# A change to a kernel

A Trainium2 kernel in Tile for eight cores. Each change is traced through the code before it is run; then its result is given, and at the end why.

## The inputs

From the reference program:

~~~python
D_MODEL = 1024
BATCH = 1
SEQ = 2048
DEPTH = 1
GRID_W = 64
CTX_LEN = 256
D_MIX = D_MODEL
D_ATTN = D_MIX // 2
D_POOL = D_MIX - D_ATTN
MLA_HEADS = 4
QK_NOPE_DIM = 128
QK_ROPE_DIM = 64
QK_HEAD_DIM = QK_NOPE_DIM + QK_ROPE_DIM
V_HEAD_DIM = D_ATTN // MLA_HEADS
Q_LORA_RANK = 256
KV_LORA_RANK = 128
ROPE_AXIS_DIM = QK_ROPE_DIM // 2
ROPE_BASE = 10000.0
POOL_WINDOWS = (2, 4, 8, 16)
POOL_GROUPS = len(POOL_WINDOWS)
POOL_GROUP_DIM = D_POOL // POOL_GROUPS
Q_BLOCK = 128
NORM_EPS = 1e-6
OFF_CQ = 0
OFF_CKV = OFF_CQ + Q_LORA_RANK
OFF_KR = OFF_CKV + KV_LORA_RANK
OFF_GA = OFF_KR + QK_ROPE_DIM
OFF_PIN = OFF_GA + D_ATTN
OFF_GP = OFF_PIN + D_POOL
D_IN_PROJ = OFF_GP + D_POOL
kernel_name = "hymba_mla_pool_adaln_prefix"
_drawn_inputs = setup_float32
def setup_float32(seed: int = 0) -> dict:
    key = jax.random.key(0)
    ks = jax.random.split(key, 20)
    f32 = jnp.float32
    nrm = lambda k, shape, s: jax.random.normal(k, shape, f32) * s
    return {
        "x": nrm(ks[0], (BATCH, SEQ, D_MODEL), 1.0),
        "c": nrm(ks[1], (BATCH, D_MODEL), 1.0),
        "ctx": nrm(ks[2], (BATCH, CTX_LEN, D_MODEL), 1.0),
        "c_ctx": nrm(ks[3], (D_MODEL,), 1.0),
        "w_mod": nrm(ks[4], (DEPTH, D_MODEL, 3 * D_MODEL), 0.5 * D_MODEL ** -0.5),
        "b_mod": nrm(ks[5], (DEPTH, 3 * D_MODEL), 0.02),
        "norm_g": 1.0 + nrm(ks[6], (DEPTH, D_MODEL), 0.1),
        "w_in": nrm(ks[7], (DEPTH, D_MODEL, D_IN_PROJ), D_MODEL ** -0.5),
        "q_lora_g": 1.0 + nrm(ks[8], (DEPTH, Q_LORA_RANK), 0.1),
        "w_uq": nrm(ks[9], (DEPTH, Q_LORA_RANK, MLA_HEADS * QK_HEAD_DIM), Q_LORA_RANK ** -0.5),
        "kv_lora_g": 1.0 + nrm(ks[10], (DEPTH, KV_LORA_RANK), 0.1),
        "w_ukv": nrm(ks[11], (DEPTH, KV_LORA_RANK, MLA_HEADS * (QK_NOPE_DIM + V_HEAD_DIM)), KV_LORA_RANK ** -0.5),
        "q_norm_g": 1.0 + nrm(ks[12], (DEPTH, QK_HEAD_DIM), 0.1),
        "k_norm_g": 1.0 + nrm(ks[13], (DEPTH, QK_HEAD_DIM), 0.1),
        "w_pool": nrm(ks[14], (DEPTH, POOL_GROUPS, POOL_GROUP_DIM, POOL_GROUP_DIM), POOL_GROUP_DIM ** -0.5),
        "pool_scale": 1.0 + nrm(ks[15], (DEPTH, D_POOL), 0.1),
        "w_out": nrm(ks[16], (DEPTH, D_MIX, D_MODEL), D_MIX ** -0.5),
    }
def setup_float32(seed=0):
    import zlib
    import numpy as np
    out = dict(_drawn_inputs(seed))
    spreads = {}
    factors = {'ctx': 8.0,
     'c_ctx': 8.0,
     'b_mod': 5.518,
     'norm_g': 2.944,
     'q_lora_g': 8.0,
     'w_uq': 4.885,
     'kv_lora_g': 8.0,
     'q_norm_g': 8.0,
     'k_norm_g': 8.0,
     'pool_scale': 4.402}
    for name, (base, spread) in spreads.items():
        noise = np.random.default_rng([zlib.crc32(name.encode()), seed]).standard_normal(out[name].shape)
        drawn = base * np.exp(spread * noise) if base else spread * noise
        out[name] = __import__('jax').numpy.asarray(drawn.astype(out[name].dtype))
    for name, factor in factors.items():
        out[name] = (out[name] * factor).astype(out[name].dtype)
    return out
def setup_inputs():
    return {k: jnp.asarray(v).astype(jnp.bfloat16) for k, v in setup_float32(0).items()}
~~~

## The kernel

This version passes the check below. Parts that the changes do not touch are left out, as marked.

~~~python
import contextlib
import numpy as np
import concourse.bass as bass
from concourse import mybir
from concourse.libnrt import (
    PhysicalAddress,
    get_dma_mask_from_physical,
    logical_to_physical_core_id,
)
AF = mybir.ActivationFunctionType
ALU = mybir.AluOpType
F32 = mybir.dt.float32
F16 = mybir.dt.float16
BF16 = mybir.dt.bfloat16
AX = mybir.AxisListType
# ... lines 16 to 22 left out
EPS = 1e-6
SCALE = 192.0 ** -0.5
# ... lines 25 to 36 left out
def _rope_table():
# ... lines 38 to 41 left out
    ang = np.concatenate([ar, ar, ac, ac], axis=-1)
    sign = np.concatenate([-np.ones(16), np.ones(16)] * 2).astype(np.float32)
    cs = np.concatenate([np.cos(ang), np.sin(ang) * sign], axis=-1).astype(np.float32)
# ... lines 45 to 59 left out
def _edge_table():
    tab = np.ones((8, 64), np.float32)
    t = np.arange(2048)
    for g, w in enumerate((2, 4, 8, 16)):
# ... lines 64 to 69 left out
def _route(arm, rank):
    phys = logical_to_physical_core_id(arm.logical - arm.logical % 8 + rank, arm.node_id_4)
    pa = PhysicalAddress.from_phys(phys, node_id=arm.node_id_4)
    return pa.pnc, pa.rid, get_dma_mask_from_physical(arm.pa.phys, phys)
def _bcast(ap, axis, n):
    a = ap.unsqueeze(axis)
    shape = list(a.shape)
    shape[axis] = n
    return a.broadcast_to(shape)
def kernel(tc, ins, outs):
    nc = tc.nc
    out = outs[0][0]
    x_d, ctx_d = ins["x"][0], ins["ctx"][0]
    w_in_d = ins["w_in"][0].rearrange("(k p) n -> p k n", p=128)
    w_out_d = ins["w_out"][0].rearrange("(k p) n -> p k n", p=128)
    w_mod_d = ins["w_mod"][0].rearrange("(p k) n -> p k n", p=128)
    const_d = nc.inline_tensor(_const_table(), name="const_tab")
# ... lines 87 to 92 stand in the diff
        sm = top.enter_context(tc.sbuf_pool(name="small", bufs=4))
        mg = cst.tile([128, 8, 6], F32, name="mg")
        kn_g = cst.tile([128, 8, 256], F16, name="kn_g")
        kr_g = cst.tile([128, 8, 256], F16, name="kr_g")
        kx_g = cst.tile([128, 8, 2, 32], F16, name="kx_g")
        q_g = cst.tile([128, 8, 2, 128], F16, name="q_g")
        v_g = cst.tile([128, 16, 129], F16, name="v_g")
# ... lines 100 to 113 stand in the diff
        def P1(name, dt=F32):
            return pp.tile([128, 512 if dt == F32 else 1024], dt, tag="p1", bufs=8, name=name)
        ccv = pro.tile([128, 2, 8], BF16, name="ccv")
        wmod = pro.tile([128, 8, 384], BF16, name="wmod")
        xt = cst.tile([128, 2, 1024], BF16, name="xt")
        con = cst.tile([128, 3, 128], F16, name="con")
        xe = pro.tile([32, 1024], BF16, name="xe")
        bm = pro.tile([1, 384], BF16, name="bm")
        NV = 19
        vec = pro.tile([NV, 128], BF16, name="vec")
        V_NG, V_QL, V_KL, V_PS, V_QN, V_KN, V_QR, V_KR = 0, 8, 10, 11, 15, 16, 17, 18
        wlat = pro.tile([128, 8, 448], BF16, name="wlat")
        wukv = pro.tile([128, 1024], BF16, name="wukv")
        wuq = pro.tile([128, 2, 768], BF16, name="wuq")
        rope = pro.tile([128, 288], F32, name="rope")
        edge = cst.tile([128, 64], F32, name="edge")
        wgate = cst.tile([128, 3, 8, 512], BF16, name="wgate")
        wpool = cst.tile([128, 4, 128], BF16, name="wpool")
        wout = cst.tile([128, 8, 1024], BF16, name="wout")
        def vrow(eng, at, n, src):
            eng.dma_start(out=vec[at : at + n, :], in_=src.rearrange("o (n f) -> (o n) f", f=128))
# ... lines 135 to 141 stand in the diff
        nc.sync.dma_start(out=con[:], in_=const_d[:, :, :])
        nc.gpsimd.dma_start(out=bm[:], in_=ins["b_mod"][0:1, :])
        vrow(nc.gpsimd, V_NG, 8, ins["norm_g"][0:1, :])
        vrow(nc.gpsimd, V_QL, 2, ins["q_lora_g"][0:1, :])
        vrow(nc.gpsimd, V_KL, 1, ins["kv_lora_g"][0:1, :])
        vrow(nc.gpsimd, V_PS, 4, ins["pool_scale"][0:1, :])
        for n_at, r_at, nm_ in ((V_QN, V_QR, "q_norm_g"), (V_KN, V_KR, "k_norm_g")):
            vrow(nc.gpsimd, n_at, 1, ins[nm_][0:1, 0:128])
            nc.sync.dma_start(
                out=vec[r_at : r_at + 1, :].rearrange("p (s d) -> p s d", s=2),
                in_=ins[nm_][0:1, 128:192].unsqueeze(1).broadcast_to([1, 2, 64]),
            )
        ident, jsum, psw = con[:, 0, :], con[:, 1, :], con[:, 2, :]
        ones = cst.tile([128, 512], BF16, name="ones")
# ... lines 156 to 159 left out
        epsc = cst.tile([128, 2], F32, name="epsc")
        nc.vector.memset(epsc[:, 0:1], EPS)
        nc.vector.memset(epsc[:, 1:2], EPS * EPS)
        sqkv = pro.tile([128, 384], BF16, name="sqkv")
        nc.vector.memset(sqkv[:, 288:384], 1.0)
        def warm(n):
# ... lines 166 to 184 stand in the diff
        nc.vector.reciprocal(ec[:], ec[:])
        sc = pro.tile([128, 8, 2], F16, name="sc")
# ... lines 187 to 192 stand in the diff
                nc.tensor.matmul(
                    pm[:, 2 * j : 2 * j + 2], lhsT=wmod[:, k, 128 * j : 128 * j + 128], rhs=sc[:, k, :], start=(k == 0), stop=False
                )
            nc.tensor.matmul(
                pm[:, 2 * j : 2 * j + 2], lhsT=bm[:, 128 * j : 128 * j + 128], rhs=ones[0:1, 0:2], start=False, stop=True
# ... lines 198 to 235 stand in the diff
        nc.tensor.transpose(pv[:, 0:NV], vec[:], identb[:])
        cols = cst.tile([128, NV], F32, name="cols")
        nc.vector.tensor_copy(cols[:], pv[:, 0:NV])
        amul = pro.tile([128, 8, 2], F32, name="amul")
# ... lines 240 to 273 stand in the diff
                    lhsT=wlat[:, k, 128 * j : 128 * j + 128],
                    rhs=hT[:, k, 0:256],
# ... lines 276 to 329 stand in the diff
        for g in range(2):
            nc.tensor.matmul(
                ssk[g][:], lhsT=one, rhs=sqk[:, 2 * g : 2 * g + 2, :].rearrange("p h c -> p (h c)"), start=True, stop=True
# ... lines 333 to 341 stand in the diff
        kx_s = pro.tile([128, 4, 2, 2, 32], F16, name="kx_s")
        krm = pro.tile([128, 288], F32, name="krm")
        groups = [
            (slice(0, 2), slice(0, 256), ssk[0][:]),
            (slice(2, 4), slice(0, 256), ssk[1][:]),
            (slice(0, 4), slice(256, 288), sskc),
        ]
        for i, (hs, csl, ss) in enumerate(groups):
            nh = hs.stop - hs.start
            dst = ak[:, hs, csl]
            nc.vector.scalar_tensor_tensor(
                dst, ss.rearrange("p (h c) -> p h c", h=nh), 1.0 / 192, _bcast(zz[:, csl], 1, nh), op0=ALU.mult, op1=ALU.add
# ... lines 354 to 366 stand in the diff
                lst[g] = P1("q")
                for h in (2 * g, 2 * g + 1):
                    o = 256 * (h % 2)
                    for j in range(2):
                        nc.tensor.matmul(
                            lst[g][:, o : o + 256], lhsT=wsel(j, h), rhs=latq[:, j, :], start=(j == 0), stop=(j == 1)
                        )
                nc.scalar.activation(dst[:, 2 * g : 2 * g + 2, :].rearrange("p h c -> p (h c)"), lst[g][:], AF.Square)
        for g in range(2):
            hs = slice(2 * g, 2 * g + 2)
# ... lines 377 to 384 stand in the diff
        nc.vector.tensor_copy(kx_s[:, :, 1], kx_s[:, :, 0])
        n = 0
        for dst, src in (
            (kn_g[:], kn_s[:].rearrange("p h t c -> p (h t) c")),
            (kr_g[:], kr_s[:].rearrange("p h t c -> p (h t) c")),
            (kx_g[:].rearrange("p r z c -> p r (z c)"), kx_s[:].rearrange("p h t z c -> p (h t) (z c)")),
        ):
            n += cc.remote_dma_broadcast_einops(dst, src, remote_sem=s_k, rearrange="R p S c -> S p R c")
# ... lines 393 to 399 stand in the diff
        qsv = q_s[:].rearrange("p (h t) z (m e) -> p h t z m e", t=2, e=2)
        for g in range(2):
            ssq[g] = P1("ssq")
            hs = slice(2 * g, 2 * g + 2)
            for j in range(2):
                nc.tensor.matmul(ssq[g][:], lhsT=one, rhs=_bcast(sqq[:, j, :], 1, 2), start=(j == 0), stop=False)
            nc.tensor.matmul(ssq[g][:], lhsT=one, rhs=sqn[:, hs, :].rearrange("p h c -> p (h c)"), start=False, stop=False)
            nc.tensor.matmul(ssq[g][:], lhsT=half[:], rhs=sqr[:, hs, :].rearrange("p h c -> p (h c)"), start=False, stop=True)
            av = aq[:, hs, :].rearrange("p h c -> p (h c)")
            nc.scalar.activation(av, ssq[g][:], AF.Ln, scale=1.0 / 192, bias=epsc[:, 1:2])
            nc.scalar.activation(av, av, AF.Exp, scale=-0.5)
            nc.gpsimd.tensor_tensor(csa[:, hs, :], aq[:, hs, :], _bcast(csq[:], 1, 2), op=ALU.mult)
        def perm(ap, t):
            return ap.rearrange("p (h m t e) -> p h m t e", h=2, t=2, e=2)[:, :, :, t, :]
        for g in range(2):
            hs = slice(2 * g, 2 * g + 2)
            av = aq[:, hs, :].rearrange("p h c -> p (h c)")
            cv = csa[:, hs, :].rearrange("p h c -> p (h c)")
            for t in range(2):
                nc.vector.scalar_tensor_tensor(
                    qsv[:, hs, t, 0], perm(qn[g][:], t), gqk[:], perm(av, t), op0=ALU.mult, op1=ALU.mult
                )
            for t in range(2):
                nc.vector.tensor_tensor(qsv[:, hs, t, 1], perm(qr[g][:], t), perm(cv, t), op=ALU.mult)
# ... lines 424 to 433 left out
        nc.vector.memset(vc_s[:, :, :, 128:129], 1.0)
        rv = pro.tile([128, 3], F32, name="rv")
# ... lines 436 to 442 stand in the diff
            nc.tensor.matmul(pvv[:n_, :], lhsT=latkv[:, 128 * t : 128 * t + n_], rhs=wv, start=True, stop=True)
            src = pvv[:n_, :].rearrange("p (h d) -> p h d", h=4)
            d0, d1 = (v_s[:, :, 0, t, 0:128], v_s[:, :, 1, t, 0:128]) if t < 2 else (vc_s[:, :, 0, 0:128], vc_s[:, :, 1, 0:128])
            nc.scalar.activation(d0, src, AF.Copy, scale=rv[:n_, t : t + 1])
# ... lines 447 to 458 left out
        pin = cst.tile([128, 4, 272], F16, name="pin")
        pe_s = cst.tile([128, 4, 16], F16, name="pe_s")
        def feat(j, f, dst):
            for k in range(8):
                nc.tensor.matmul(
                    dst, lhsT=wgate[:, j, k, 128 * f : 128 * f + 128], rhs=hT[:, k, 0:256], start=(k == 0), stop=(k == 7)
                )
        for f2 in range(2):
            ph = P1("ph")
            for f in range(2):
                feat(1, 2 * f2 + f, ph[:, 256 * f : 256 * f + 256])
            nc.scalar.copy(pin[:, 2 * f2 : 2 * f2 + 2, 8:264], ph[:].rearrange("p (f c) -> p f c", f=2))
# ... lines 471 to 479 left out
        nc.sync.dma_start(out=pin[:, :, 0:8], in_=pev[:, bass.ds(pid, 1), :, 8:16].rearrange("p o f c -> p (o f) c"))
        nc.sync.dma_start(out=pin[:, :, 264:272], in_=pev[:, bass.ds(pid + 2, 1), :, 0:8].rearrange("p o f c -> p (o f) c"))
        for w in (wgate[0:1, 0, 0, 0:1], wpool[0:1, 0, 0:1], wout[0:1, 0, 0:1], wout[0:1, 4, 0:1]):
            nc.gpsimd.tensor_copy(w, v_g[0:1, 0, 0:1])
        nc.sync.dma_start(out=wpool[:], in_=ins["w_pool"][0].rearrange("g c d -> c g d"))
        bulk_gate(0)
        nc.sync.dma_start(out=wout[:, 0:4, :], in_=w_out_d[:, 0:4, :])
        nc.sync.dma_start(out=wout[:, 4:8, :], in_=w_out_d[:, 4:8, :])
        grow = cst.tile([128, 1024], F32, name="grow")
        gcol = pro.tile([128, 8], F16, name="gcol")
        nc.vector.tensor_copy(gcol[:], mod[:, 16:24, 0])
        for hf in range(2):
            pgr = P1("pgr")
            for k in range(4):
                nc.tensor.matmul(
                    pgr[:, 128 * k : 128 * k + 128],
                    lhsT=gcol[:, 4 * hf + k : 4 * hf + k + 1].broadcast_to([128, 128]),
                    rhs=ident,
                    start=True,
                    stop=True,
                )
# ... lines 501 to 511 stand in the diff
        def spread(a):
            for z in range(2):
# ... lines 514 to 517 left out
                        for i in range(2):
                            nc.gpsimd.tensor_copy(q1v[:, z, i, b], qgv[:, z, b, 1, :, :, 2 * i : 2 * i + 2])
# ... lines 520 to 526 stand in the diff
            if pc == 0:
                return q_u[0][:, z, 2 * jj : 2 * jj + 2, :].rearrange("p r c -> p (r c)")
            return q_u[1][:, z, pc - 1, 4 * jj : 4 * jj + 4, :].rearrange("p r c -> p (r c)")
        sS, nmt, pS, tS, pTS, poS = {}, {}, {}, {}, {}, {}
        def qk(g):
            ti, u = divmod(g, 3)
            pc, jj = TILES[ti]
            if u == 0:
                nmt[ti] = sm.tile([128, 3], F32, name="nmt")
            s = sS[g] = pa_.tile([128, 1024], F32, tag="s", bufs=2, name="s")
            for c0, cn in ((0, 512), (512, 256)):
                k0 = 768 * u + c0
                for z, kf in ((0, knf), (1, krf)):
                    rhs = kf[:, k0 : k0 + cn] if k0 < 2048 else kx_g[:, :, z, :]
                    nc.tensor.matmul(s[:, c0 : c0 + cn], lhsT=qtile(pc, jj, z), rhs=rhs, start=(z == 0), stop=(z == 1))
# ... lines 542 to 552 stand in the diff
            for j in range(6):
                nc.tensor.transpose(tp[:, 128 * j : 128 * j + 128], p[:, 128 * j : 128 * j + 128], ident)
            pT = pTS[g] = wk.tile([128, 768], F16, name="pT")
# ... lines 556 to 559 left out
        def pv_mm(g):
            ti, u = divmod(g, 3)
            if u == 0:
                poS[ti] = pa_.tile([128, 512], F32, tag="o", bufs=2, name="po")
            pT = pTS.pop(g)
            for j in range(6):
                kt = 6 * u + j
                rhs = v_g[:, kt, :] if kt < 16 else vx_g[:, kt - 16, :]
                nc.tensor.matmul(
                    poS[ti][:, 129 * u : 129 * u + 129], lhsT=pT[:, 128 * j : 128 * j + 128], rhs=rhs, start=(j == 0), stop=(j == 5)
                )
        onS = {}
        def combine(ti):
            po = poS.pop(ti)
            pov = po[:, 0:387].rearrange("p (u d) -> p u d", u=3)
            nm = nmt.pop(ti)
            nmin = sm.tile([128, 1], F32, name="nmin")
            nc.vector.tensor_reduce(nmin[:], nm[:], axis=AX.X, op=ALU.min)
            w = sm.tile([128, 3], F32, name="w")
            nc.scalar.activation(w[:], nm[:], AF.Exp, scale=-1.0, bias=nmin[:])
            lw = sm.tile([128, 3], F32, name="lw")
            nc.vector.tensor_tensor(lw[:], pov[:, :, 128], w[:], op=ALU.mult)
            rt = sm.tile([128, 1], F32, name="rt")
            nc.vector.tensor_reduce(rt[:], lw[:], axis=AX.X, op=ALU.add)
            nc.vector.reciprocal(rt[:], rt[:])
            nc.vector.tensor_scalar(w[:], w[:], rt[:], None, op0=ALU.mult)
# ... lines 586 to 609 stand in the diff
                for k in range(8):
                    ff = 2 * f2 + f
                    nc.tensor.matmul(
                        pg[:, 256 * f : 256 * f + 256],
                        lhsT=wgate[:, j, k, 128 * ff : 128 * ff + 128],
                        rhs=hT[:, k, 0:256],
                        start=(k == 0),
                        stop=(k == 7),
# ... lines 618 to 633 stand in the diff
                cur, width, step = pin[:, g, :], 272, 1
                while step < w:
                    width -= step
                    nx = wk.tile([128, 272], F32, name="win")
                    nc.gpsimd.tensor_tensor(nx[:, 0:width], cur[:, 0:width], cur[:, step : step + width], op=ALU.add)
# ... lines 639 to 641 left out
                for e0, c0 in ((0, 0), (8, 248)):
                    sl = slice(o + c0, o + c0 + 8)
                    nc.gpsimd.tensor_tensor(cur[:, sl], cur[:, sl], edge[:, e0 + 16 * g : e0 + 16 * g + 8], op=ALU.mult)
                nc.gpsimd.tensor_scalar(cur[:, o : o + 256], cur[:, o : o + 256], 1.0 / w, None, op0=ALU.mult)
                nc.gpsimd.tensor_tensor(pooled[:, g, :], cur[:, o : o + 256], pin[:, g, 8:264], op=ALU.subtract)
        def fold(ks):
            for k in ks:
                nc.gpsimd.tensor_tensor(wg[:, k, :], wout[:, k, :], grow[:], op=ALU.mult)
        def pool_mix():
            for g2 in range(2):
                py = FB("py")
                for g in range(2):
                    nc.tensor.matmul(
                        py[:, 256 * g : 256 * g + 256], lhsT=wpool[:, 2 * g2 + g, :], rhs=pooled[:, 2 * g2 + g, :], start=True, stop=True
                    )
                for g in range(2):
                    gg = 2 * g2 + g
                    nc.vector.scalar_tensor_tensor(
                        brp[:, gg, :],
                        py[:, 256 * g : 256 * g + 256],
                        cols[:, V_PS + gg : V_PS + gg + 1],
                        sg[:, 1, gg, :],
# ... lines 664 to 666 left out
                yield
        def rows_base(a, hf):
            pb = FB("pb")
            sl = slice(512 * hf, 512 * hf + 512)
            for g in range(4):
                nc.tensor.matmul(
                    pb[:], lhsT=brp[:, g, 128 * a : 128 * a + 128], rhs=wout[:, 4 + g, sl], start=(g == 0), stop=(g == 3)
                )
                if g == 1:
                    yield
            nc.vector.tensor_tensor(base[:, a, sl], pb[:], grow[:, sl], op=ALU.mult)
            nc.gpsimd.tensor_tensor(base[:, a, sl], base[:, a, sl], xt[:, a, sl], op=ALU.add)
            yield
# ... lines 680 to 683 left out
        yo = at.tile([128, 2, 1024], BF16, name="yo")
        bra = at.tile([128, 2, 4, 128], F16, name="bra")
        def send_o(pc):
            n = cc.remote_dma_broadcast_einops(o_g[pc][:], o_s[pc][:], remote_sem=s_o[pc], rearrange="R p S c -> S p R c")
            cc.wait_inc(s_o[pc], n, acquire=[o_g[pc][:]])
        def mult_o(pc):
            a, ih = PIECES[pc]
            p0, p1 = (0, 128) if pc == 0 else (64 * ih, 64 * ih + 64)
            if pc == 0:
                bv = bra[:, 0].rearrange("p h (i t c) -> p t h i c", i=2, t=2)
                ov = o_g[0][:].rearrange("p (h t) (i c) -> p t h i c", t=2, i=2)
                sv = sg[:, 0, :, 0:128].rearrange("p h (i t c) -> p t h i c", i=2, t=2)
                for t in range(2):
                    nc.vector.tensor_tensor(bv[:, t], ov[:, t], sv[:, t], op=ALU.mult)
            else:
                nc.vector.tensor_tensor(
                    bra[:, 1, :, p0:p1],
                    o_g[pc][:].rearrange("p (h t) c -> p h (t c)", t=2),
                    sg[:, 0, :, 128 + p0 : 128 + p1],
                    op=ALU.mult,
                )
        def project(pc):
            a, ih = PIECES[pc]
            p0, p1 = (0, 128) if pc == 0 else (64 * ih, 64 * ih + 64)
            for hf in range(2):
                py_ = FB("py_") if pc < 2 or hf else pa_.tile([128, 512], F32, tag="o", bufs=2, name="py_")
                sl = slice(512 * hf, 512 * hf + 512)
                for h in range(4):
                    nc.tensor.matmul(py_[0:p1, :], lhsT=bra[:, a, h, 0:p1], rhs=wg[:, h, sl], start=(h == 0), stop=(h == 3))
                    if h == 1 and pc < 2:
                        yield
                nc.vector.tensor_tensor(yo[p0:p1, a, sl], py_[p0:p1, :], base[p0:p1, a, sl], op=ALU.add)
                if pc < 2:
                    yield
# ... lines 718 to 724 stand in the diff
                    routing_id=rid,
                    dma_engine_mask=mask,
                )
            for arm in tc.SwitchCoreId([POOL, SP], n=128):
# ... lines 729 to 746 stand in the diff
        late = []
        spread(0)
# ... lines 749 to 751 left out
        softmax(1)
        windows()
# ... lines 754 to 781 stand in the diff
            pass
        for it in late:
            for _ in it:
                pass
        combine(7)
# ... lines 787 to 789 left out
        for _ in project(2):
            pass
~~~

## The check

Each version is built for the chip and then run in the instruction-level simulator with its race detector on. The run must end, and the outputs must be finite and agree with the reference within bounds. A version can fail by a data race, a semaphore race, a deadlock, NaN or inf, wrong values, a read of memory that it has not written, or a refusal by the build. The simulator fills memory that was never written with NaN and refuses most reads of bytes that still belong to an earlier tile. Tile gives a tile its slot at its first write; tiles of one tag take their slots in the order in which the code first writes them, while other ready work may be reordered; a deadlock over slots is found when the kernel is built.

## Change 1, to the kernel above

~~~diff
--- before.py
+++ after.py
@@ -87,6 +87,7 @@
     rope_d = nc.inline_tensor(_rope_table(), name="rope_tab")
     edge_d = nc.inline_tensor(_edge_table(), name="edge_tab")
     vctx_d = nc.dram_tensor("vctx_land", [8, 32, 129], F16)
+    yg_d = nc.dram_tensor("rows_land", [2, 8, 128, 1024], BF16)
     nc.scalar.preload_act_table_set("natural_log_exp_and_others")
     with contextlib.ExitStack() as top:
         cst = top.enter_context(tc.sbuf_pool(name="const", bufs=1))
@@ -100,14 +101,16 @@
         vx_g = cst.tile([128, 2, 129], F16, name="vx_g")
         pe_g = cst.tile([128, 10, 64], F16, name="pe_g")
         o_g = [cst.tile([128, 8, w], F16, name=f"o_g{i}") for i, w in enumerate((64, 32, 32))]
-        yg = [cst.tile([128, 8, 1024], BF16, name=f"yg{a}") for a in range(2)]
-        ygp = [yg[0][:], yg[1][0:64], yg[1][64:128]]
+        ygp = [yg_d[0], yg_d[1, :, 0:64], yg_d[1, :, 64:128]]
         land = [mg[:], kn_g[:], kr_g[:], kx_g[:], q_g[:], v_g[:], vctx_d[:, :, :], pe_g[:, 1:9, :]]
-        land += [o[:] for o in o_g] + [y[:] for y in yg]
+        land += [o[:] for o in o_g] + [yg_d[:, :, :, :]]
         cc = top.enter_context(tc.collective(replica_groups=GROUPS, shared_outs=land, sems=11))
         s_mod, s_k, s_q, s_v, s_pe = cc.sems[0:5]
         s_o, s_y = cc.sems[5:8], cc.sems[8:11]
         top.enter_context(tc.manual_schedule(engines={PE, ACT, DVE, POOL}))
+        q_u = [cst.tile([128, 2, 8, 64], F16, name="q_u0"), cst.tile([128, 2, 2, 8, 32], F16, name="q_u1")]
+        o_s = [cst.tile([128, 8, w], F16, name=f"o_s{i}") for i, w in enumerate((64, 32, 32))]
+        wk = top.enter_context(tc.sbuf_pool(name="work", bufs=3))
         pro_st = contextlib.ExitStack()
         pro = pro_st.enter_context(tc.sbuf_pool(name="pro", bufs=1))
         pp = pro_st.enter_context(tc.psum_pool(name="psum0", bufs=1))
@@ -135,7 +138,7 @@
         nc.scalar.dma_start(out=wmod[:, 0:4, :], in_=w_mod_d[:, 0:4, :])
         nc.scalar.dma_start(out=wmod[:, 4:8, :], in_=w_mod_d[:, 4:8, :])
         nc.sync.dma_start(out=ccv[:, 0, :], in_=ins["c"][0, :].rearrange("(p k) -> p k", p=128))
-        nc.sync.dma_start(out=ccv[:, 1, :], in_=ins["c_ctx"][:].rearrange("(p k) -> p k", p=128))
+        nc.gpsimd.dma_start(out=ccv[:, 1, :], in_=ins["c_ctx"][:].rearrange("(p k) -> p k", p=128))
         nc.sync.dma_start(out=xt[:, 0, :], in_=x_d[0:128, :])
         nc.sync.dma_start(out=xt[:, 1, :], in_=x_d[128:256, :])
         nc.sync.dma_start(out=xe[:], in_=ctx_d[:, :])
@@ -166,19 +169,9 @@
             pw = P1("pw")
             for _ in range(n):
                 nc.tensor.matmul(pw[:], lhsT=one, rhs=ones[:], start=True, stop=True)
-        nc.vector.tensor_copy(wlat[0:1, 0, 0:1], wmod[0:1, 4, 0:1])
-        nc.sync.dma_start(out=wlat[:, :, 128:448], in_=w_in_d[:, :, 128:448])
-        nc.sync.dma_start(out=wlat[:, :, 0:128], in_=w_in_d[:, :, 0:128])
-        nc.sync.dma_start(out=wukv[:], in_=ins["w_ukv"][0])
-        pid = nc.sync.partition_id()
-        nc.sync.dma_start(out=rope[:], in_=rope_d[bass.ds(pid, 1), :, :].rearrange("o p c -> (o p) c"))
-        nc.sync.dma_start(out=wuq[:], in_=ins["w_uq"][0].rearrange("(k p) n -> p k n", p=128))
-        nc.sync.dma_start(out=edge[:], in_=edge_d[bass.ds(pid, 1), :].broadcast_to([128, 64]))
         def bulk_gate(j):
             nc.sync.dma_start(out=wgate[:, j], in_=w_in_d[:, :, O_GA + 512 * j : O_GA + 512 * j + 512])
-        bulk_gate(1)
-        bulk_gate(2)
-        warm(5)
+        warm(8)
         ec = pro.tile([128, 16], F32, name="ec")
         nc.scalar.activation(ec[:], ccv[:].rearrange("p c k -> p (c k)"), AF.Exp, scale=-1.0)
         nc.vector.tensor_scalar(ec[:], ec[:], 1.0, None, op0=ALU.add)
@@ -187,6 +180,8 @@
         nc.vector.tensor_tensor(
             sc[:].rearrange("p k c -> p c k"), ec[:].rearrange("p (c k) -> p c k", c=2), ccv[:], op=ALU.mult
         )
+        nc.vector.tensor_copy(wlat[0:1, 0, 128:129], sc[0:1, 0, 0:1])
+        nc.sync.dma_start(out=wlat[:, :, 128:448], in_=w_in_d[:, :, 128:448])
         pm = P1("pm")
         for j in range(3):
             for k in range(8):
@@ -198,38 +193,45 @@
             )
         m = pro.tile([128, 6], F32, name="m")
         nc.vector.tensor_copy(m[:], pm[:, 0:6])
+        nc.vector.tensor_copy(wlat[0:1, 0, 0:1], m[0:1, 0:1])
+        nc.sync.dma_start(out=wlat[:, :, 0:128], in_=w_in_d[:, :, 0:128])
+        nc.sync.dma_start(out=wukv[:], in_=ins["w_ukv"][0])
+        pid = nc.sync.partition_id()
+        nc.sync.dma_start(out=rope[:], in_=rope_d[bass.ds(pid, 1), :, :].rearrange("o p c -> (o p) c"))
+        nc.sync.dma_start(out=wuq[:], in_=ins["w_uq"][0].rearrange("(k p) n -> p k n", p=128))
+        nc.sync.dma_start(out=edge[:], in_=edge_d[bass.ds(pid, 1), :].broadcast_to([128, 64]))
+        bulk_gate(1)
+        bulk_gate(2)
         n = cc.remote_dma_broadcast_einops(mg[:], m[:], remote_sem=s_mod, repeat="R p f -> S p R f")
         cc.wait_inc(s_mod, n, acquire=[mg[:]])
         mod = mg[:].rearrange("p r (j c) -> p (r j) c", c=2)
         xn = pro.tile([128, 2, 1024], F16, name="xn")
         xen = pro.tile([32, 1024], F16, name="xen")
-        junk = pro.tile([128, 2, 1024], BF16, name="junk")
         ssx = pro.tile([128, 3], F32, name="ssx")
         rx = pro.tile([128, 3], F32, name="rx")
         def rstd(j, n_):
             nc.scalar.activation(rx[:n_, j : j + 1], ssx[:n_, j : j + 1], AF.Ln, scale=1.0 / 1024, bias=epsc[:n_, 0:1])
             nc.scalar.activation(rx[:n_, j : j + 1], rx[:n_, j : j + 1], AF.Exp, scale=-0.5)
-        nc.scalar.activation(junk[:, 0, :], xt[:, 0, :], AF.Square, accum_out=ssx[:, 0:1])
+        nc.scalar.activation(xn[:, 0, :], xt[:, 0, :], AF.Square, accum_out=ssx[:, 0:1])
         rstd(0, 128)
         nc.vector.scalar_tensor_tensor(
-            junk[:, 1, :], xt[:, 1, :], 1.0, xt[:, 1, :], op0=ALU.mult, op1=ALU.mult, accum_out=ssx[:, 1:2]
+            xn[:, 1, :], xt[:, 1, :], 1.0, xt[:, 1, :], op0=ALU.mult, op1=ALU.mult, accum_out=ssx[:, 1:2]
         )
         nc.vector.tensor_scalar(xn[:, 0, :], xt[:, 0, :], rx[:, 0:1], None, op0=ALU.mult)
-        nc.scalar.activation(junk[:32, 0, :], xe[:], AF.Square, accum_out=ssx[:32, 2:3])
+        nc.scalar.activation(xen[:], xe[:], AF.Square, accum_out=ssx[:32, 2:3])
         rstd(1, 128)
         rstd(2, 32)
         nc.vector.tensor_scalar(xn[:, 1, :], xt[:, 1, :], rx[:, 1:2], None, op0=ALU.mult)
         nc.vector.tensor_scalar(xen[:], xe[:], rx[:32, 2:3], None, op0=ALU.mult)
-        warm(3)
-        pts = [P1("pt", F16) for _ in range(3)]
-        for a in range(3):
+        warm(5)
+        pts = [P1("pt", F16) for _ in range(2)]
+        ptc = P1("ptc", F16)
+        for a in range(2):
             for k in range(8):
-                sl = slice(128 * k, 128 * k + 128)
-                o = 288 * (k % 3) + 128 * a
-                if a < 2:
-                    nc.tensor.transpose(pts[k // 3][:, o : o + 128], xn[:, a, sl], ident)
-                else:
-                    nc.tensor.transpose(pts[k // 3][:, o : o + 32], xen[:, sl], ident[0:32, 0:32])
+                o = 256 * (k % 4) + 128 * a
+                nc.tensor.transpose(pts[k // 4][:, o : o + 128], xn[:, a, 128 * k : 128 * k + 128], ident)
+        for k in range(8):
+            nc.tensor.transpose(ptc[:, 32 * k : 32 * k + 32], xen[:, 128 * k : 128 * k + 128], ident[0:32, 0:32])
         identb = pro.tile([NV, NV], BF16, name="identb")
         nc.vector.tensor_copy(identb[:], ident[0:NV, 0:NV])
         pv = pp.tile([128, 1024], BF16, tag="p1", bufs=8, name="pv")
@@ -240,34 +242,48 @@
         nc.vector.tensor_scalar(amul[:], mod[:, 8:16, :], 1.0, None, op0=ALU.add)
         nc.vector.tensor_tensor(amul[:], amul[:], _bcast(cols[:, V_NG : V_NG + 8], 2, 2), op=ALU.mult)
         wkr = pro.tile([128, 8, 128], BF16, name="wkr")
-        wqr = pro.tile([128, 2, 4, 128], BF16, name="wqr")
+        wqr = pro.tile([128, 2, 4, 128], F16, name="wqr")
         kr_w = wlat[:, :, 384:448]
         nc.gpsimd.tensor_copy(wkr[:, :, 0:64], kr_w)
         for b in range(2):
             for s in range(2):
                 o, i_ = 32 * b + 16 * s, 32 * b + 16 * (1 - s)
                 nc.gpsimd.tensor_copy(wkr[:, :, 64 + o : 80 + o], kr_w[:, :, i_ : i_ + 16])
+        wkv = pro.tile([128, 1024], F16, name="wkv")
+        nc.gpsimd.tensor_scalar(wkv[:], wukv[:], cols[:, V_KL : V_KL + 1], None, op0=ALU.mult)
+        wq = pro.tile([128, 2, 768], F16, name="wq")
         for j in range(2):
-            qr_w = wuq[:, j, :].rearrange("p (h d) -> p h d", h=4)[:, :, 128:192]
+            nc.gpsimd.tensor_scalar(wq[:, j, :], wuq[:, j, :], cols[:, V_QL + j : V_QL + j + 1], None, op0=ALU.mult)
+        for j in range(2):
+            qr_w = wq[:, j, :].rearrange("p (h d) -> p h d", h=4)[:, :, 128:192]
             nc.gpsimd.tensor_copy(wqr[:, j, :, 0:64], qr_w)
             for b in range(2):
                 for s in range(2):
                     o, i_ = 32 * b + 16 * s, 32 * b + 16 * (1 - s)
                     nc.gpsimd.tensor_copy(wqr[:, j, :, 64 + o : 80 + o], qr_w[:, :, i_ : i_ + 16])
+        grc = pro.tile([128, 2], BF16, name="grc")
+        nc.vector.tensor_copy(grc[:], pv[:, V_QR : V_QR + 2])
+        psg = P1("psg")
+        nc.tensor.matmul(psg[:, 0:2], lhsT=psw, rhs=grc[:], start=True, stop=True)
+        gsw = pro.tile([128, 2], F32, name="gsw")
+        nc.vector.tensor_copy(gsw[:], psg[:, 0:2])
+        nc.vector.tensor_scalar(gsw[:, 0:1], gsw[:, 0:1], -SCALE, None, op0=ALU.mult)
+        csq = pro.tile([128, 256], F32, name="csq")
+        csk = pro.tile([128, 288], F32, name="csk")
         hT = cst.tile([128, 8, 288], F16, name="hT")
         lkv, lkr, lq = P1("lkv"), P1("lkr"), P1("lq")
         for k in range(8):
-            src = pts[k // 3][:, 288 * (k % 3) : 288 * (k % 3) + 288]
+            src = pts[k // 4][:, 256 * (k % 4) : 256 * (k % 4) + 256]
             nc.vector.tensor_scalar(
-                hT[:, k, 0:256], src[:, 0:256], amul[:, k, 0:1], mod[:, k, 0:1], op0=ALU.mult, op1=ALU.add
+                hT[:, k, 0:256], src, amul[:, k, 0:1], mod[:, k, 0:1], op0=ALU.mult, op1=ALU.add
             )
             nc.scalar.activation(
-                hT[:, k, 256:288], src[:, 256:288], AF.Identity, scale=amul[:, k, 1:2], bias=mod[:, k, 1:2]
+                hT[:, k, 256:288], ptc[:, 32 * k : 32 * k + 32], AF.Identity, scale=amul[:, k, 1:2], bias=mod[:, k, 1:2]
             )
             f = dict(start=(k == 0), stop=(k == 7))
             nc.tensor.matmul(lkv[:, 0:288], lhsT=wlat[:, k, 256:384], rhs=hT[:, k, :], **f)
             nc.tensor.matmul(lkr[:, 0:288], lhsT=wkr[:, k, :], rhs=hT[:, k, :], **f)
-        for j in range(2):
+        def lq_mm(j):
             for k in range(8):
                 nc.tensor.matmul(
                     lq[:, 256 * j : 256 * j + 256],
@@ -276,54 +292,42 @@
                     start=(k == 0),
                     stop=(k == 7),
                 )
+        lq_mm(0)
         ckv_p, kr_p = lkv[:, 0:288], lkr[:, 0:288]
         latkv = pro.tile([128, 288], F16, name="latkv")
-        nc.vector.tensor_scalar(latkv[:], ckv_p, cols[:, V_KL : V_KL + 1], None, op0=ALU.mult)
-        nc.scalar.activation(sqkv[:, 0:288], ckv_p, AF.Square)
+        nc.vector.tensor_copy(latkv[:], ckv_p)
+        nc.vector.tensor_scalar(csk[:], rope[:], gsw[:, 1:2], None, op0=ALU.mult)
         sqkr = pro.tile([128, 288], BF16, name="sqkr")
         nc.scalar.activation(sqkr[:], kr_p, AF.Square)
-        grc = pro.tile([128, 2], BF16, name="grc")
-        nc.vector.tensor_copy(grc[:], pv[:, V_QR : V_QR + 2])
-        psg = P1("psg")
-        nc.tensor.matmul(psg[:, 0:2], lhsT=psw, rhs=grc[:], start=True, stop=True)
-        gsw = pro.tile([128, 2], F32, name="gsw")
-        nc.vector.tensor_copy(gsw[:], psg[:, 0:2])
-        csq = pro.tile([128, 256], F32, name="csq")
-        csk = pro.tile([128, 288], F32, name="csk")
-        nc.vector.tensor_scalar(csk[:], rope[:], gsw[:, 1:2], None, op0=ALU.mult)
+        nc.scalar.activation(sqkv[:, 0:288], latkv[:], AF.Square)
         tk = pro.tile([128, 288], F16, name="tk")
         nc.vector.tensor_tensor(tk[:], kr_p, csk[:], op=ALU.mult)
         k4 = [P1("k4a"), P1("k4b")]
         kc = P1("kc")
         for h in range(4):
-            wk_ = wukv[:, 256 * h : 256 * h + 128]
+            wk_ = wkv[:, 256 * h : 256 * h + 128]
             o = 256 * (h % 2)
             nc.tensor.matmul(k4[h // 2][:, o : o + 256], lhsT=wk_, rhs=latkv[:, 0:256], start=True, stop=True)
         for h in range(4):
-            wk_ = wukv[:, 256 * h : 256 * h + 128]
+            wk_ = wkv[:, 256 * h : 256 * h + 128]
             nc.tensor.matmul(kc[:, 32 * h : 32 * h + 32], lhsT=wk_, rhs=latkv[:, 256:288], start=True, stop=True)
         for t in range(3):
             nc.tensor.matmul(kc[:, 128 + t : 129 + t], lhsT=sqkv[:, 128 * t : 128 * t + 128], rhs=ones[:, 0:1], start=True, stop=True)
         stm, sts = P1("stm"), P1("sts")
         nc.tensor.matmul(stm[:, 0:288], lhsT=one, rhs=sqkv[:, 0:288], start=True, stop=True)
         nc.tensor.matmul(sts[:, 0:288], lhsT=half[:], rhs=sqkr[:], start=True, stop=True)
-        latq = pro.tile([128, 2, 256], F16, name="latq")
-        for j in range(2):
-            nc.vector.tensor_scalar(
-                latq[:, j, :], lq[:, 256 * j : 256 * j + 256], cols[:, V_QL + j : V_QL + j + 1], None, op0=ALU.mult
-            )
         sqk = pro.tile([128, 4, 256], BF16, name="sqk")
         sqkc = pro.tile([128, 128], BF16, name="sqkc")
         for g in range(2):
             nc.scalar.activation(sqk[:, 2 * g : 2 * g + 2, :].rearrange("p h c -> p (h c)"), k4[g][:], AF.Square)
         nc.scalar.activation(sqkc[:], kc[:, 0:128], AF.Square)
         sqq = pro.tile([128, 2, 256], BF16, name="sqq")
-        nc.scalar.activation(sqq[:].rearrange("p j c -> p (j c)"), lq[:], AF.Square, scale=float((0.75 * EPS) ** 0.5))
         mb = pro.tile([128, 288], F32, name="mb")
         nc.vector.tensor_scalar(mb[:], stm[:, 0:288], 1.0 / 128, EPS, op0=ALU.mult, op1=ALU.add)
         zz = pro.tile([128, 288], F32, name="zz")
         nc.vector.tensor_scalar(zz[:], sts[:, 0:288], 1.0 / 192, EPS, op0=ALU.mult, op1=ALU.add)
-        nc.vector.tensor_tensor(zz[:], zz[:], mb[:], op=ALU.mult)
+        nc.gpsimd.tensor_tensor(zz[:], zz[:], mb[:], op=ALU.mult)
+        lq_mm(1)
         krd = P1("krd")
         nc.tensor.matmul(krd[:, 0:288], lhsT=jsum, rhs=tk[:], start=True, stop=True)
         ssk = [P1("ssk0"), P1("ssk1")]
@@ -333,9 +337,12 @@
             )
         sskc = kc[:, 256:384]
         nc.tensor.matmul(sskc, lhsT=one, rhs=sqkc[:], start=True, stop=True)
+        latq = pro.tile([128, 2, 256], F16, name="latq")
+        nc.vector.tensor_copy(latq[:].rearrange("p j c -> p (j c)"), lq[:])
         sqm = pro.tile([128, 288], F32, name="sqm")
         nc.scalar.activation(sqm[:], mb[:], AF.Ln)
         nc.scalar.activation(sqm[:], sqm[:], AF.Exp, scale=0.5)
+        nc.scalar.activation(sqq[:], latq[:], AF.Square, scale=float((0.75 * EPS) ** 0.5))
         ak = pro.tile([128, 4, 288], F32, name="ak")
         kn_s = pro.tile([128, 4, 2, 256], F16, name="kn_s")
         kr_s = pro.tile([128, 4, 2, 256], F16, name="kr_s")
@@ -354,13 +361,12 @@
             )
             nc.scalar.activation(dst, dst, AF.Ln)
             nc.scalar.activation(dst, dst, AF.Exp, scale=-0.5)
-            if i == 0:
-                nc.vector.tensor_tensor(krm[:], krd[:, 0:288], sqm[:], op=ALU.mult)
+        nc.vector.tensor_tensor(krm[:], krd[:, 0:288], sqm[:], op=ALU.mult)
         qn, qr, ssq = [None] * 2, [None] * 2, [None] * 2
         sqn = pro.tile([128, 4, 256], BF16, name="sqn")
         sqr = pro.tile([128, 4, 256], BF16, name="sqr")
         for lst, wsel, dst in (
-            (qn, lambda j, h: wuq[:, j, 192 * h : 192 * h + 128], sqn),
+            (qn, lambda j, h: wq[:, j, 192 * h : 192 * h + 128], sqn),
             (qr, lambda j, h: wqr[:, j, h, :], sqr),
         ):
             for g in range(2):
@@ -377,8 +383,12 @@
             a_ = ak[:, hs, 0:256]
             nc.vector.tensor_tensor(kn_s[:, hs, 0, :], k4[g][:].rearrange("p (h c) -> p h c", h=2), a_, op=ALU.mult)
             nc.vector.tensor_tensor(kr_s[:, hs, 0, :], _bcast(krm[:, 0:256], 1, 2), a_, op=ALU.mult)
-            nc.vector.tensor_copy(kn_s[:, hs, 1, :], kn_s[:, hs, 0, :])
-            nc.vector.tensor_copy(kr_s[:, hs, 1, :], kr_s[:, hs, 0, :])
+            if g == 0:
+                nc.gpsimd.tensor_copy(kn_s[:, hs, 1, :], kn_s[:, hs, 0, :])
+                nc.gpsimd.tensor_copy(kr_s[:, hs, 1, :], kr_s[:, hs, 0, :])
+            else:
+                nc.gpsimd.tensor_copy(kn_s[:, hs, 1, :], kn_s[:, hs, 0, :])
+                nc.vector.tensor_copy(kr_s[:, hs, 1, :], kr_s[:, hs, 0, :])
         a_ = ak[:, :, 256:288]
         nc.vector.tensor_tensor(kx_s[:, :, 0, 0, :], kc[:, 0:128].rearrange("p (h c) -> p h c", h=4), a_, op=ALU.mult)
         nc.vector.tensor_tensor(kx_s[:, :, 0, 1, :], _bcast(krm[:, 256:288], 1, 4), a_, op=ALU.mult)
@@ -393,7 +403,9 @@
         cc.wait_inc(s_k, n, acquire=[kn_g[:], kr_g[:], kx_g[:]])
         nc.vector.tensor_scalar(csq[:], rope[:, 0:256], gsw[:, 0:1], None, op0=ALU.mult)
         gqk = pro.tile([128, 1], F32, name="gqk")
-        nc.vector.tensor_tensor(gqk[:], cols[:, V_QN : V_QN + 1], cols[:, V_KN : V_KN + 1], op=ALU.mult)
+        nc.vector.scalar_tensor_tensor(
+            gqk[:], cols[:, V_QN : V_QN + 1], -SCALE, cols[:, V_KN : V_KN + 1], op0=ALU.mult, op1=ALU.mult
+        )
         aq = pro.tile([128, 4, 256], F32, name="aq")
         csa = pro.tile([128, 4, 256], F32, name="csa")
         q_s = pro.tile([128, 8, 2, 128], F16, name="q_s")
@@ -436,7 +448,7 @@
         nc.vector.tensor_scalar(rv[:], kc[:, 128:131], 1.0 / 128, EPS, op0=ALU.mult, op1=ALU.add)
         nc.scalar.activation(rv[:], rv[:], AF.Ln)
         nc.scalar.activation(rv[:], rv[:], AF.Exp, scale=-0.5)
-        wv = wukv[:].rearrange("p (h s d) -> p h s d", h=4, s=2)[:, :, 1, :]
+        wv = wkv[:].rearrange("p (h s d) -> p h s d", h=4, s=2)[:, :, 1, :]
         for t in range(3):
             n_ = 128 if t < 2 else 32
             pvv = P1("pvv")
@@ -501,11 +513,9 @@
             nc.scalar.copy(grow[:, 512 * hf : 512 * hf + 512], pgr[:])
         pro_st.close()
         at = top.enter_context(tc.sbuf_pool(name="att", bufs=1))
-        wk = top.enter_context(tc.sbuf_pool(name="work", bufs=3))
         pa_ = top.enter_context(tc.psum_pool(name="psum1", bufs=1))
         def FB(name):
             return pa_.tile([128, 512], F32, tag="f", bufs=1, name=name)
-        q_u = [at.tile([128, 2, 8, 64], F16, name="q_u0"), at.tile([128, 2, 2, 8, 32], F16, name="q_u1")]
         qgv = q_g[:].rearrange("p r z (b m a w) -> p z b a r m w", b=2, a=2, w=4)
         q0v = q_u[0][:].rearrange("p z m (r b w) -> p z b r m w", r=8, b=2)
         q1v = q_u[1][:].rearrange("p z i m (r b e) -> p z i b r m e", r=8, b=2)
@@ -520,7 +530,6 @@
         knf = kn_g[:].rearrange("p r c -> p (r c)")
         krf = kr_g[:].rearrange("p r c -> p (r c)")
         PIECES = ((0, 0), (1, 0), (1, 1))
-        o_s = [at.tile([128, 8, w], F16, name=f"o_s{i}") for i, w in enumerate((64, 32, 32))]
         TILES = [(0, j) for j in range(4)] + [(1, 0), (1, 1), (2, 0), (2, 1)]
         NU = 24
         def qtile(pc, jj, z):
@@ -542,11 +551,9 @@
         def softmax(g):
             ti, u = divmod(g, 3)
             s, nm = sS.pop(g), nmt[ti][:, u : u + 1]
-            mx = sm.tile([128, 1], F32, name="mx")
-            nc.vector.tensor_reduce(mx[:], s[:, 0:768], axis=AX.X, op=ALU.max)
-            nc.vector.tensor_scalar(nm, mx[:], -SCALE, None, op0=ALU.mult)
+            nc.vector.tensor_reduce(nm, s[:, 0:768], axis=AX.X, op=ALU.min)
             p = pS[g] = wk.tile([128, 768], F16, name="p")
-            nc.scalar.activation(p[:], s[:, 0:768], AF.Exp, scale=SCALE, bias=nm)
+            nc.scalar.activation(p[:], s[:, 0:768], AF.Exp, scale=-1.0, bias=nm)
         def flip(g):
             p = pS.pop(g)
             tp = pa_.tile([128, 1024], F16, tag="t", bufs=1, name="tp")
@@ -586,24 +593,27 @@
             acc = wk.tile([128, 128], F32, name="acc")
             nc.vector.tensor_scalar(acc[:], pov[:, 0, 0:128], w[:, 0:1], None, op0=ALU.mult)
             nc.vector.scalar_tensor_tensor(acc[:], pov[:, 1, 0:128], w[:, 1:2], acc[:], op0=ALU.mult, op1=ALU.add)
-            on = onS[ti] = wk.tile([128, 128], F16, name="on")
+            on = wk.tile([128, 128], F16, name="on")
+            onS[ti] = (on, po)
             nc.vector.scalar_tensor_tensor(on[:], pov[:, 2, 0:128], w[:, 2:3], acc[:], op0=ALU.mult, op1=ALU.add)
         def o_out(ti):
             pc, jj = TILES[ti]
-            to = pa_.tile([128, 1024], F16, tag="t", bufs=1, name="to")
-            nc.tensor.transpose(to[:, 0:128], onS.pop(ti)[:], ident)
+            on, po = onS.pop(ti)
+            to = po[:, 448:512].bitcast(F16)
+            nc.tensor.transpose(to, on[:], ident)
             if pc == 0:
                 dst = o_s[0][:, 2 * jj : 2 * jj + 2, :].rearrange("p r (w b) -> p r b w", b=16)
-                src = to[:, 0:128].rearrange("p (r b w) -> p r b w", r=2, b=16)
+                src = to.rearrange("p (r b w) -> p r b w", r=2, b=16)
             else:
                 dst = o_s[pc][:, 4 * jj : 4 * jj + 4, :].rearrange("p r (e b) -> p r b e", b=16)
-                src = to[:, 0:128].rearrange("p (r b e) -> p r b e", r=4, b=16)
+                src = to.rearrange("p (r b e) -> p r b e", r=4, b=16)
             nc.vector.tensor_copy(dst, src)
         sg = at.tile([128, 2, 4, 256], F16, name="sg")
         pooled = at.tile([128, 4, 256], F16, name="pooled")
         brp = at.tile([128, 4, 256], F16, name="brp")
         wg = at.tile([128, 4, 1024], F16, name="wg")
         base = at.tile([128, 2, 1024], F32, name="base")
+        pend = []
         def gates(j, f2):
             pg = FB("pg")
             for f in range(2):
@@ -618,16 +628,20 @@
                     )
                     if k % 4 == 3 and (f, k) != (1, 7):
                         yield
-            e = wk.tile([128, 512], F32, name="e")
-            gh = wk.tile([128, 512], F16, name="gh")
-            nc.scalar.activation(e[:], pg[:], AF.Exp, scale=-1.0)
+            e = wk.tile([128, 512], F32, bufs=2, name="e")
+            gh = wk.tile([128, 512], F16, bufs=2, name="gh")
             nc.vector.tensor_copy(gh[:], pg[:])
+            def act0():
+                nc.scalar.activation(e[:], gh[:], AF.Exp, scale=-1.0)
+            def act1():
+                nc.scalar.activation(e[:], e[:], AF.Ln, bias=1.0)
+            def act2():
+                nc.scalar.activation(e[:], e[:], AF.Exp, scale=-1.0)
+                nc.gpsimd.tensor_tensor(
+                    sg[:, j // 2, 2 * f2 : 2 * f2 + 2, :].rearrange("p f c -> p (f c)"), gh[:], e[:], op=ALU.mult
+                )
+            pend.extend([act0, act1, act2])
             yield
-            nc.scalar.activation(e[:], e[:], AF.Ln, bias=1.0)
-            nc.scalar.activation(e[:], e[:], AF.Exp, scale=-1.0)
-            nc.gpsimd.tensor_tensor(
-                sg[:, j // 2, 2 * f2 : 2 * f2 + 2, :].rearrange("p f c -> p (f c)"), gh[:], e[:], op=ALU.mult
-            )
         def windows():
             for g in range(4):
                 w = 2 << g
@@ -718,7 +732,7 @@
             for arm in tc.SwitchCoreId([POOL], n=128):
                 pnc, rid, mask = _route(arm, 0)
                 cc.remote_dma(
-                    yg[a][p0:p1, arm.logical % 8, :],
+                    yg_d[a, arm.logical % 8, p0:p1, :],
                     yo[p0:p1, a, :],
                     remote_sem=s_y[pc],
                     pid=pnc,
@@ -729,18 +743,18 @@
                 if arm.logical % 8 == 0:
                     cc.wait_inc(s_y[pc], n_in, acquire=[ygp[pc]])
                     nc.sync.dma_start(
-                        out=out.rearrange("(r a p) f -> a p r f", r=8, a=2)[a, p0:p1], in_=yg[a][p0:p1]
+                        out=out.rearrange("(r a p) f -> a r p f", r=8, a=2)[a, :, p0:p1], in_=ygp[pc]
                     )
             yield
         def fillers():
             yield from gates(2, 0)
             yield from gates(2, 1)
+            yield from gates(0, 0)
             yield from pool_mix()
-            yield from gates(0, 0)
             yield from gates(0, 1)
+            yield from rows_base(0, 0)
             fold((0, 1, 2, 3))
-            for hf in range(2):
-                yield from rows_base(0, hf)
+            yield from rows_base(0, 1)
             for hf in range(2):
                 yield from rows_base(1, hf)
         fill = fillers()
@@ -754,28 +768,29 @@
         spread(1)
         for g in range(NU):
             flip(g)
-            if g % 3 == 0 and g > 0:
-                combine(g // 3 - 1)
             if g + 2 < NU:
                 qk(g + 2)
                 softmax(g + 2)
-            nf = 2 if g < 12 else 1
-            for _ in range(nf):
+            if g % 3 == 0 and g > 0:
+                combine(g // 3 - 1)
+            if pend:
+                pend.pop(0)()
+            for _ in range(2 if g < 10 else 1):
                 if next(fill, 0) == 0 and late:
                     if next(late[0], 0) == 0:
                         late.pop(0)
             pv_mm(g)
-            if g % 3 == 0 and g > 0:
+            if g % 3 == 1 and g > 1:
                 ti = g // 3 - 1
                 o_out(ti)
                 if ti == 3:
                     send_o(0)
                 if ti == 5:
                     send_o(1)
-            if g == 14:
+            if g == 15:
                 mult_o(0)
                 late.append(project(0))
-            if g == 20:
+            if g == 21:
                 mult_o(1)
                 late.append(project(1))
         for _ in fill:
~~~

### Trace

1. Hunks in order.
 - DRAM `yg_d` [2,8,128,1024] replaces the SBUF tiles `yg`; `ygp` and `land` follow it. `q_u`, `o_s` and pool `wk` move ahead of `pro`.
 - `c_ctx` load goes to the gpsimd queue. The `wlat`, `wukv`, `rope`, `wuq`, `edge` and gate loads move behind `sc` and `m`.
 - `junk` goes; the squares land in `xn` and `xen`. The transposes use two `pt` banks and one `ptc`.
 - `wkv` and `wq` carry the lora gains; `psg`/`gsw` come earlier; `lq` is made in two parts; `latq` and `zz` move.
 - `krm` leaves the loop; some key copies go to gpsimd; `-SCALE` moves into `gqk` and `gsw`; softmax uses a min.
 - `o_out` transposes into `po[:, 448:512]`.
 - `gates` puts its activations on the list `pend`. Filler order, filler counts and the `o_out` timing change.

2. Landing in DRAM. Rank r sends `yo[p0:p1, a, :]` to `yg_d[a, arm.logical % 8, p0:p1, :]`. Rank 0 waits on `s_y[pc]` and copies `ygp[pc]`, shape [8, p1-p0, 1024], to `out` viewed as `a r p f` and sliced `[a, :, p0:p1]`. Piece 1 is a=1, rows 0:64, piece 2 rows 64:128, and both match `ygp`. The row index is r*256 + a*128 + p, as before. Each piece has its own semaphore and its own bytes. Closed by `acquire=[ygp[pc]]`.

3. SBUF space in the prologue. Gone: `yg`, 32 KiB, and `junk`, 4 KiB. New beside `pro`: `q_u` 4 KiB, `o_s` 2 KiB, `wkv` 2 KiB, `wq` 3 KiB, and `wk` at about 21 KiB (`p` and `pT` 4.5 each, `win` 3.2, `e` 4, `gh` 2, the rest about 2.3). The net is a few KiB less. `pro` opens after `wk`, so closing it before `at` opens keeps the stack order.

4. Do the delayed loads lose an ordering? The copies to `wlat[0:1, 0, 128:129]` and `wlat[0:1, 0, 0:1]` overlap the later DMAs, so each DMA follows its copy. Their sources, `sc` and `m`, are written first. `pid` is still defined before the `pin` loads.

5. Squares into F16. `x` squared stays below about 30. `ctx` at spread 8 squares to about 1300 to 2000, far under 65504. The sums go to F32 `ssx`, and `xn` and `xen` are overwritten by the scaled rows, which depend on `rx`.

6. Transposes. `o = 256 * (k % 4) + 128 * a` ends at most at 768+128+128 = 1024 F16, one 2 KiB bank. `ptc` uses 256 columns. The `hT` reads use the same offsets.

7. The eight `p1` slots, in order of first write: `pw`, `pm`, `pw`, `pt`, `pt`, `ptc`, `pv`, `psg`, then `lkv`, `lkr`, `lq`, `k4a`, `k4b`, `kc`, `stm`, `sts`, `krd`, `ssk0`, `ssk1`.
 `lkv`, `lkr` and `lq` can take the slots of `pw`, `pm`, `pw`. `k4a`, `k4b` and `kc` follow the `hT` reads; `stm` follows `grc`; `sts` follows the `gsw` copy; `krd` follows the `latkv` copy. `ssk1` could want the slot of `lq`, whose last reader is the `latq` copy on DVE. That copy needs only `lq_mm(1)`, ahead of `krd` on PE, and stands ahead of every `ak` op on DVE. No cycle. `qn` and `qr` take slots of tiles whose readers precede them.

8. `lq` in two groups. `lq_mm(1)` has `start` in the bank that already holds part 0. The Trainium skill's PSUM page says `first_mm` clears the bits and not the data. Part 0 is complete, so its sums stay.

9. Gains and signs. `wkv` scales each kv-rank row by `cols[:, V_KL]`, and `latkv` is now raw; keys and values both use `wkv`. `wq[:, j]` takes `V_QL + j`, matching the rows of `vec`. The squares are still of raw latents. Scores now hold -SCALE times the product: `gqk` carries it for nope and `gsw[:, 0:1]` for rope, while the key side reads `gsw[:, 1:2]`. `nm` is the minimum, and `exp(-s + nm)` equals the old softmax. `combine` reads the same `nm`. Closed.

10. `to = po[:, 448:512].bitcast(F16)` is 64 words, 128 F16, outside columns 0:387. `on` is computed after every other read of that `po`, so the PE write cannot meet a DVE read in this bank. The pair writes are aligned with unit step. The other `po` slot serves the running tile, and this slot is next wanted at g = 3(ti+2), after `o_out` at g = 3(ti+1)+1.

11. Who writes `sg` before its readers? `act2` alone writes `sg[:, j // 2, 2*f2 : 2*f2+2]`, and it is issued only when popped: one pop per trip, ahead of the fillers. A `gates` call yields at (0,3), (0,7), (1,3) and at its end, so it takes four `next` calls, and the fourth extends `pend`. For g < 10 a trip makes two calls, numbers 2g+1 and 2g+2.
 - g=0: calls 1, 2. g=1: calls 3, 4; `pend` = A0 A1 A2 from `gates(2,0)`.
 - g=2: pop A0; calls 5, 6. g=3: pop A1; calls 7, 8; B0 B1 B2 from `gates(2,1)` join.
 - g=4: pop A2, which writes `sg[:, 1, 0:2]`; calls 9, 10.
 - g=5: pop B0; calls 11, 12; C0 C1 C2 from `gates(0,0)` join.
 - g=6: pop B1; calls 13, 14.

12. Calls 13 and 14 belong to `pool_mix`, since `gates(2,0)`, `gates(2,1)` and `gates(0,0)` used twelve. Its `yield` stands at the level of `py = FB("py")`, one per `g2`. Call 13 does g2=0 and reads `sg[:, 1, 0]` and `sg[:, 1, 1]`, written by A2. Call 14 does g2=1 and reads `sg[:, 1, 2]` and `sg[:, 1, 3]`. Their only writer is B2, which is popped at g=7.

13. Can anything else supply those bytes? `sg` is a fresh tile of `at`, opened after `pro` closed, and no printed line fills it. The arguments of the `pool_mix` operation end in three left-out lines, which must hold its two ops and the closing bracket. The left-out lines before the loop are unchanged and cannot touch the new list `pend`. An early `next(fill)` there would not rescue it: two extra calls put B2 at g=6 and the read at g=5. A2's write of 0:2 gives `sg` its slot, but 2:4 stays unwritten. A tracked dependency cannot help either, because in code order the read comes first; B2 is merely made to wait for it.

14. The remaining new orders. `sg[:, 0]` comes from C2 at g=10 and from D2 at g=13 (`gates(0,1)`, calls 15 to 18, ends at g=8); `mult_o(0)` is at g=15. `gh` has two slots: the third is first written at g=5 after A2 at g=4, the fourth at g=8 after B2 at g=7. No slot cycle.

15. Weighing. The prologue and the DRAM landing close. The certain fault, fixed by code order on every schedule, is the DVE read of `sg[:, 1, 2:4]` at g=6 before `act2` of `gates(2, 1)` at g=7. Those bytes are unwritten or left from the closed `pro` pool, so the forecast is a refused read. NaN or wrong values would only follow from it.

Verdict before the run: it reads memory that it has not written, or goes out of bounds (chance of passing: 4 in 100).

### Result

The version read memory that it had not written, or went out of bounds.

~~~text
concourse.bass_interp.WorkerFailure: Worker process crashed during simulation: 1 (exit code 1), 2 (exit code 1), 3 (exit code 1), 4 (exit code 1), 5 (exit code 1), 6 (exit code 1), 7 (exit code 1), 8 (exit code 1)
Worker 1 raised RuntimeError: Attempt to read data for sbuf tensor sg_611 (id: 88) accessed memory that's potentially conflicting with
- wmod_132 (line 120, id: 23)
(The other workers' errors are in this exception's `raised`, and on stderr.)
~~~

## Trying a fix

Steps 11 to 13 found it: `sg_611` (id 88) is `sg`, and the bytes at `sg[:, 1, 2:4]` still belong to `wmod_132` (id 23, line 120) of `pro`. `pool_mix` must follow the pop of `gates(2, 1)`'s `act2`; placing it after `gates(0, 1)` supplies that.

~~~diff
--- before.py
+++ after.py
@@ -751,6 +751,6 @@
             yield from gates(2, 1)
             yield from gates(0, 0)
+            yield from gates(0, 1)
             yield from pool_mix()
-            yield from gates(0, 1)
             yield from rows_base(0, 0)
             fold((0, 1, 2, 3))
~~~

Calls 13 to 16 now run `gates(0, 1)` at g=6 and 7, and calls 17 and 18 run `pool_mix` at g=8, after B2 at g=7. The fourth `gh` is first written at g=7, behind that trip's pop, so two slots suffice. D2 stays at g=13, before `mult_o(0)`. The filler total stays 26. The remaining risk is a fault hidden later, in the DRAM landing, its count in left-out lines, or the transposes into `po`. Chance of passing: 77 in 100.

The patched version passed the check.

The run confirms that no refused read is left once both calls of `pool_mix` stand at g=8, behind the pop at g=7; the patched version was not run on a chip. The patch cures the fault by order alone. It gives up the change's place for `pool_mix` ahead of `gates(0, 1)`. The safety still rests on the match of calls to pops, so a new filler count has to be recounted.

## Why change 1 failed

The check states the rule: most reads of bytes that still belong to an earlier tile are refused. Here the earlier tile is `wmod`, of the closed pool `pro`. A dependency only orders a read behind writes that stand before it in code order.

Before the change the activations and the multiply that writes `sg` stood inline in `gates`, so they were issued before the generator went on to `pool_mix`.

A chip would be harmed: the `scalar_tensor_tensor` takes leftover bytes as an operand, and `brp` comes out wrong.

The trace in hindsight. Steps 11 to 13 decided it, and they hold: recounted, the calls, pops and `sg` slices agree, and so does the test with two extra calls in step 13.

Step 13 rested partly on left-out lines, for the ends of the `pool_mix` operation and the lines before the loop; the result agrees with what it inferred. The message settles the doubt in step 15 between unwritten and leftover bytes: they are leftovers of `pro`. It names neither the reading instruction nor the slice of `sg`; those come from the count in steps 11 and 12, and the patch, which moves only `pool_mix` behind that pop, bears them out. The first result stops at a refused read and does not settle all the closings of steps 2 to 10; the patched version keeps those parts of the change and ends without a fault there in the simulator.

To carry over. When inline writes become callbacks on a queue that a loop drains at a fixed rate, count generator calls against pops trip by trip, and check that each callback is popped in code order before the first read of the bytes it writes.
